# A change to a kernel

A Trainium2 kernel in raw Bass. Each change is traced through the code before it is run; then its result is given, and at the end why.

## The inputs

From the reference program:

~~~python
D_MODEL = 1024
BATCH = 1
SEQ = 512
DEPTH = 2
HEAD_DIM = 64
N_GROUPS = 4
GROUP_WIDTH = D_MODEL // N_GROUPS
D_MIX = N_GROUPS * GROUP_WIDTH
A_Q_HEADS = GROUP_WIDTH // HEAD_DIM
A_KV_HEADS = 2
D_Q_HEADS = GROUP_WIDTH // HEAD_DIM
D_KV_HEADS = 2
B_HEADS = GROUP_WIDTH // HEAD_DIM
C_HEADS = GROUP_WIDTH // HEAD_DIM
CONV_WIDTH = 3
WINDOW = 128
BLOCK = 128
GRID_W = 64
AXIS_DIM = HEAD_DIM // 2
ROPE_THETA = 10000.0
D_FF = 4 * D_MODEL
LN_EPS = 1e-5
RMS_EPS = 1e-6
DN_ALPHA = (2 * DEPTH) ** 0.25
DN_BETA = (8 * DEPTH) ** -0.25
NEG_INF = -1e30
SPLIT_SIZES = (
    A_Q_HEADS * HEAD_DIM, A_KV_HEADS * HEAD_DIM, A_KV_HEADS * HEAD_DIM,
    GROUP_WIDTH, GROUP_WIDTH, GROUP_WIDTH,
    GROUP_WIDTH,
    D_Q_HEADS * HEAD_DIM, D_KV_HEADS * HEAD_DIM, D_KV_HEADS * HEAD_DIM,
)
D_IN_PROJ = 2048
kernel_name = 'hymba_style_hybrid_encoder'
_drawn_inputs = setup_inputs
def setup_inputs(seed: int = 0) -> dict:
    key = jax.random.key(seed)
    ks = jax.random.split(key, 16)
    f32 = jnp.float32
    nrm = lambda k, shape: jax.random.normal(k, shape, dtype=f32)
    return {
        'x': nrm(ks[0], (BATCH, SEQ, D_MODEL)),
        'ln_in_g': 1.0 + 0.02 * nrm(ks[1], (D_MODEL,)),
        'ln_in_b': 0.02 * nrm(ks[2], (D_MODEL,)),
        'w_in': nrm(ks[3], (DEPTH, D_MODEL, D_IN_PROJ)) * D_MODEL ** -0.5,
        'conv_w': nrm(ks[4], (DEPTH, CONV_WIDTH, GROUP_WIDTH)) * CONV_WIDTH ** -0.5,
        'sink': 0.5 * nrm(ks[5], (DEPTH, A_Q_HEADS)),
        'qn_g': 1.0 + 0.02 * nrm(ks[6], (DEPTH, HEAD_DIM)),
        'kn_g': 1.0 + 0.02 * nrm(ks[7], (DEPTH, HEAD_DIM)),
        'grp_g': 1.0 + 0.02 * nrm(ks[8], (DEPTH, D_MIX)),
        'w_out': nrm(ks[9], (DEPTH, D_MIX, D_MODEL)) * (D_MIX ** -0.5) * DN_BETA,
        'ln1_g': 1.0 + 0.02 * nrm(ks[10], (DEPTH, D_MODEL)),
        'ln1_b': 0.02 * nrm(ks[11], (DEPTH, D_MODEL)),
        'w1': nrm(ks[12], (DEPTH, D_MODEL, D_FF)) * (D_MODEL ** -0.5) * DN_BETA,
        'w2': nrm(ks[13], (DEPTH, D_FF, D_MODEL)) * (D_FF ** -0.5) * DN_BETA,
        'ln2_g': 1.0 + 0.02 * nrm(ks[14], (DEPTH, D_MODEL)),
        'ln2_b': 0.02 * nrm(ks[15], (DEPTH, D_MODEL)),
    }
def setup_inputs(seed=0):
    import zlib
    import numpy as np
    out = dict(_drawn_inputs(seed))
    spreads = {}
    factors = {'sink': 8.0, 'qn_g': 8.0, 'kn_g': 8.0, 'grp_g': 5.751}
    for name, (base, spread) in spreads.items():
        noise = np.random.default_rng([zlib.crc32(name.encode()), seed]).standard_normal(out[name].shape)
        drawn = base * np.exp(spread * noise) if base else spread * noise
        out[name] = __import__('jax').numpy.asarray(drawn.astype(out[name].dtype))
    for name, factor in factors.items():
        out[name] = (out[name] * factor).astype(out[name].dtype)
    return out
~~~

## The kernel

This version passes the check below. Parts that the changes do not touch are left out, as marked.

~~~python
import math
from contextlib import ExitStack
import numpy as np
import concourse.bass as bass
from concourse import mybir
F32 = mybir.dt.float32
F32R = mybir.dt.float32r
ALU = mybir.AluOpType
ACT = mybir.ActivationFunctionType
AX_X = mybir.AxisListType.X
P = 128
D_MODEL = 1024
SEQ = 512
DEPTH = 2
HEAD_DIM = 64
GROUP = 256
# ... lines 17 to 26 left out
KT = D_MODEL // P
BANK = 512
BLOCK = 2048
RAW = 2
RING = 4
# ... lines 32 to 49 left out
CHUNK_ADDS = 14
LANDED = (MLP0 // RAW + 2 * CHUNKS, MLP0 // RAW + 3 * CHUNKS)
QK = GROUP + P
QK_HEADS = QK // HEAD_DIM
UNITS = 32
PAIRS = UNITS // 2
HALF = SEQ // 2 + 1
COL_CONV, COL_GRP, COL_HEADS, COL_SINK = 0, 6, 10, 14
N_COLS = 18
PER_LAYER = dict(
    w_hi=MLP0 + CHUNKS * CHUNK_OPERANDS, w_lo=MLP0 + CHUNKS * CHUNK_OPERANDS, w_sum=4 * CHUNKS, gained_hi=3, gained_lo=3, w_hi_part=2 * (PARTS - 1), w_lo_part=2 * (PARTS - 1), products=MLP_G0 + CHUNKS * CHUNK_G,
    turned=4 * TOK, h_hi=4 * TOK, h_lo=4 * TOK,
    stats=6, moments=3, row_sum=5, neg_mean=5, row_square=5, var_ready=8, rstd=8, centred=16, normed=16, rows=32,
    param=32,
    qk_gain=TOK, qk_square=TOK, dv_copied=TOK, qk_sum=TOK, qk_eps=TOK, qk_rstd=1, qk_unit=TOK,
    rope_cos=TOK, folded_even=1, rope_sin=2 * TOK, qk_roped=2 * TOK, tk_copied=2 * TOK, aq_hi=4, aq_lo=4, bu_copied=2,
    conv_step=8, conv_out=2, group_square=4, square_added=2, square_sum=2,
# ... lines 67 to 73 stand in the diff
    return 2 * kv + j
def gain_column(b, j):
    return COL_GRP + 2 + j if b == IN_BLOCKS + 1 else COL_HEADS + 2 * (b - IN_BLOCKS - 2) + j
def unit(u):
    qb, j, kv = (u % 16) // 4, (u // 2) % 2, u % 2
    if u >= 16:
        return True, j, kv, qb, 0, TOK
    return False, j, kv, qb, max(0, qb - 1), min(TOK, qb + 2)
STAGES = 4
# ... lines 83 to 94 stand in the diff
for _g in range(3):
    SIDE_STEPS.update({4 * _g + _t: w_items(_g, _t, _t + 1) for _t in range(TOK) if (_g, _t) != (2, 3)})
SIDE_STEPS[3] = [("s", 1)] + SIDE_STEPS[3]
SIDE_STEPS.update({11: [("w", 2, 3, 0)], 12: [("w", 2, 3, 1)], 13: [("w", 3, 0, 0)], 14: [("w", 3, 0, 1)],
                   15: w_items(3, 1, 2), 16: w_items(3, 2, 4)})
SIDE = sum((SIDE_STEPS[_step] for _step in sorted(SIDE_STEPS)), [])
FIRST_OF = {}
for _step in sorted(SIDE_STEPS):
    FIRST_OF[_step] = sum(len(SIDE_STEPS[_s]) for _s in SIDE_STEPS if _s < _step)
def sides_of(step):
    return range(FIRST_OF[step], FIRST_OF[step] + len(SIDE_STEPS[step])) if step in SIDE_STEPS else ()
def kind_before(k, kind):
    return sum(s[0] == kind for s in SIDE[:k])
def adds_before(k):
    return kind_before(k, "w")
def last_add(k):
    return max([adds_before(i) + 1 for i in range(k) if SIDE[i][0] == "w" and SIDE[i][2:] == SIDE[k][2:]], default=0)
def build(nc, x_in, w_in, cols_in, rows_in, qk_gain_in, rope_in, dist_in, dft_in, head_dft_in, ident_first_in, out):
    ctx = ExitStack()
    with ctx:
        sems = {}
# ... lines 116 to 120 left out
        def place(name, shape, dt=F32, at=None):
            size = 4 * math.prod(shape[1:])
            offset = top[0] if at is None else at
            t = nc.alloc_sbuf_tensor_at(name, list(shape), dt, offset=offset)
            if at is None:
                top[0] += (size + 31) // 32 * 32
                assert top[0] <= nc.sbuf_usable_end, (name, top[0])
            return t, offset
        x, _ = place("x", [P, TOK, D_MODEL])
        h_hi, at_hi = place("h_hi", [P, KT, SEQ], F32R)
        h_lo, at_lo = place("h_lo", [P, KT, SEQ], F32R)
        mix_hi, _ = place("mix_hi", [P, KT, SEQ], F32R, at=at_hi)
        mix_lo, _ = place("mix_lo", [P, KT, SEQ], F32R, at=at_lo)
        w_raw, _ = place("w_raw", [P, RAW, BLOCK])
        w_hi, _ = place("w_hi", [P, RING, BLOCK], F32R)
        w_lo, _ = place("w_lo", [P, RING, BLOCK], F32R)
        hid_hi, at_hid = place("hid_hi", [P, HALF_KT, 7, HALF_TOK], F32R)
        hid_lo, _ = place("hid_lo", [P, HALF_KT, 7, HALF_TOK], F32R)
        w_third, at_third = place("w_third", [P, BLOCK])
        rest = [at_hid]
        def share(name, shape, dt=F32):
            t, _ = place(name, shape, dt, at=rest[0])
            rest[0] += 4 * math.prod(shape[1:])
            assert rest[0] <= at_third
            return t
        tk = share("tk", [P, TOK, GROUP + P])
        qkr = share("qkr", [P, TOK, QK])
        dv = share("dv", [P, TOK, P])
        dq_odd = share("dq_odd", [P, 2, SEQ], F32R)
        ak_twice, _ = place("ak_twice", [P, TOK, GROUP], at=rest[0])
        dq = share("dq", [P, 2, SEQ])
        dq_lo, _ = place("dq_lo", [P, 2, SEQ], F32R, at=rest[0] - 4 * 2 * SEQ)
        dk_twice, _ = place("dk_twice", [P, TOK, GROUP], at=rest[0])
        dk_lo = share("dk_lo", [P, 2, SEQ], F32R)
        pT_even = share("pT_even", [P, 2, BANK])
        y, at_y = place("y", [P, 2, SEQ])
        at_bz = rest[0] + 4 * (STAGES - 1) * BANK
# ... lines 158 to 164 stand in the diff
        dk_hi, _ = place("dk_hi", [P, 2, SEQ], F32R, at=at_hid + 4 * TOK * (GROUP + P))
        co, _ = place("co", [P, 2, SEQ], F32, at=at_lo + 4 * 4 * SEQ)
        ak_hi, _ = place("ak_hi", [P, 2, SEQ], F32R, at=at_hi + 4 * 6 * SEQ)
        ak_lo, _ = place("ak_lo", [P, 2, SEQ], F32R, at=at_lo + 4 * 6 * SEQ)
        sqg, _ = place("sqg", [P, 2, SEQ], F32, at=at_y)
        at_sqd = rest[0]
        sqd = share("sqd", [P, 2, QK])
        rope_a = share("rope_a", [P, QK])
        rope_b = share("rope_b", [P, QK])
        even, _ = place("even", [P, 2, GROUP], F32, at=at_sqd + 4 * 2 * QK)
        freq, _ = place("freq", [P, 2, BANK], F32, at=at_sqd)
        head_square, _ = place("head_square", [P, GROUP], F32, at=at_sqd)
        sine, _ = place("sine", [P, 2, SEQ - HALF], F32, at=at_sqd + 4 * 2 * BANK)
        rows, at_rows = place("rows", [P, 2 * D_MODEL])
        aq, _ = place("aq", [P, 2, 2, SEQ], F32R, at=at_rows)
        hid_sum, _ = place("hid_sum", [P, 4, HALF_TOK], F32, at=at_rows)
        qk_gain, _ = place("qk_gain", [P, QK])
        cols, _ = place("cols", [P, N_COLS])
        pT_odd, _ = place("pT_odd", [P, 2, BANK], F32, at=rest[0])
        pT = (pT_even, pT_odd)
        folded = share("folded", [P, TOK, GROUP])
        dist = share("dist", [P, 3 * P])
        dft, _ = place("dft", [P, TOK // 2, SEQ], F32, at=at_third)
        rope, _ = place("rope", [P, 2, TOK, HEAD_DIM], F32, at=at_third + 4 * (TOK // 2) * SEQ)
        head_dft, _ = place("head_dft", [P, 2, P], F32, at=at_third + 4 * ((TOK // 2) * SEQ + 2 * TOK * HEAD_DIM))
        ident_first, _ = place("ident_first", [P, P + 2 * KT])
        ident, first = ident_first[:, 0:P], ident_first[:, P:P + 2 * KT]
        ones, _ = place("ones", [P, 1])
        half_neg, _ = place("half_neg", [P, TOK * QK_HEADS])
        bn, _ = place("bn", [P, TOK, 2, 6])
        moments, _ = place("moments", [P, TOK, 2])
        row_sum, _ = place("row_sum", [P, 5])
        neg_mean, _ = place("neg_mean", [P, 5])
        row_square, _ = place("row_square", [P, 5])
        var_eps, _ = place("var_eps", [P, TOK])
        rstd, _ = place("rstd", [P, TOK])
        qk_ss, _ = place("qk_ss", [P, TOK, QK_HEADS])
        qk_r, _ = place("qk_r", [P, TOK, QK_HEADS])
        mean_sq, _ = place("mean_sq", [P, 4, TOK])
        group_r, _ = place("group_r", [P, 4, TOK])
        neg_mx, _ = place("neg_mx", [P, 2])
        p_sum, _ = place("p_sum", [P, 2, 4])
        inv, _ = place("inv", [P, 2, 4])
        bank = [ctx.enter_context(nc.psum_tensor(f"bank{i}", [P, BANK], F32)) for i in range(8)]
# ... lines 209 to 220 left out
        last_scaled = sem("last_scaled")
        last_normed = sem("last_normed")
        for name in PER_LAYER:
            sem(name)
        out_written = sem("out_written")
        def twice(heads):
            return heads.rearrange("p (h d) -> p h d", h=2).unsqueeze(2).to_broadcast([P, 2, 2, HEAD_DIM])
        def at_(l, name, n):
            return l * PER_LAYER[name] + n
        def wait(eng, l, name, n):
            eng.wait_ge(sems[name], at_(l, name, n))
        def turn_bank(which, t, half):
            return bank[2 * t + half if which else 4 + half]
        def first_row(which, half):
            return bank[(2, 6)[which] + half]
        def turned_half(which, t, half):
# ... lines 237 to 243 stand in the diff
            return l * PER_LAYER["w_lo"] + c * CHUNK_OPERANDS + (MLP0 + i)
        def raw_of(i):
            if i in (B22, B21, CHUNK_OPERANDS + W0):
                return w_third[:]
            return w_raw[:, 1 if i in (W1, W3, T3, CHUNK_OPERANDS + W1) else 0, :]
        block = ctx.enter_context(nc.Block())
        @block.sync
        def _(sp):
            def load_weights(b, half):
                c = slice(half * BLOCK // 2, (half + 1) * BLOCK // 2)
                sp.dma_start(w_raw[:, b, c], w_in[b, :, c]).then_inc((w_half_landed, w_landed)[half][b], 16)
            def load_tile(t):
                sp.dma_start(x[:, t, :], x_in[t]).then_inc(x_landed[t], 16)
            for n in range(2):
                c = slice(n * BANK, (n + 1) * BANK)
                sp.dma_start(x[:, 0, c], x_in[0, :, c]).then_inc(x_half_landed[n], 16)
# ... lines 260 to 327 left out
        def _(pe):
# ... lines 329 to 372 left out
            for l in range(DEPTH):
# ... lines 374 to 390 left out
                def weights_low(t, kts):
                    for kt in kts:
# ... lines 393 to 395 left out
                        done = pe.matmul(dst, t_hi, m_lo, start=False, stop=kt == KT - 1)
                        if kt == KT - 1:
                            done.then_inc(sems["products"], 1)
# ... lines 399 to 468 left out
                def scores(u):
                    in_d, j, kv, qb, k0, k1 = unit(u)
# ... lines 471 to 476 left out
                    if u >= 2:
                        wait(pe, l, "probs", u - 1)
                    q, k = slice(qb * P, (qb + 1) * P), slice(k0 * P, k1 * P)
                    both = (dq_even, dq_odd)[kv][:, j, q] if in_d else aq[:, kv, j, q]
                    dst = bank[u % 2][:, 0:(k1 - k0) * P]
# ... lines 482 to 499 left out
                def side(k):
# ... lines 501 to 516 left out
                    elif item[0] == "w":
# ... lines 518 to 520 left out
                        if g == 0:
                            wait(pe, l, "mix_lo", 2)
                        elif g == 1:
                            wait(pe, l, "fourier_lo", 2)
                        else:
                            wait(pe, l, "mix_lo", 2 + 4 * (g - 2) + t + 1)
                        for j in range(2):
                            c = 2 * g + j
                            last = three(b[:], mix_hi[:, c, t * P:(t + 1) * P], mix_lo[:, c, t * P:(t + 1) * P],
                                         *w_cols(IN_BLOCKS + g, j, D_MODEL, n * BANK, BANK), j == 0, j == 1)
                        last.then_inc(sems["products"], 1)
                def turn_stream(t):
                    name, n = {1: ("prob_copied", UNITS), 2: ("mix_lo", 10), 3: ("added", 32)}[t]
                    wait(pe, l, name, n)
                    turn_half(l, 1, t, 0)
                    turn_half(l, 1, t, 1)
                for ct in range(2):
                    wait(pe, l, "freq_copied", ct + 1)
                    done = 0
                    for which, n, at in ((0, HALF // 2 + 1, 0), (1, HALF // 2 - 1, HALF + 1), (0, HALF // 2, 1), (1, HALF // 2, HALF)):
                        last = pe.matmul(bank[4 + ct][:, at:at + 2 * n - 1:2], head_dft[:, which, :],
                                         freq[:, ct, done:done + n], start=True, stop=True)
                        done += n
                    last.then_inc(sems["mixed"], 1)
                side(0)
                def sum_quad(q):
                    wait(pe, l, "out_square_added", q + 1)
                    pe.matmul(bank[4 + q % 2][:, GROUP:GROUP + 1], head_square[:, 0:P], ones[:], start=True, stop=True)\
                      .then_inc(sems["quad_sum"], 1)
                def turn_probs(u):
                    _, _, _, _, k0, k1 = unit(u)
                    wait(pe, l, "scaled_odd" if u % 2 else "scaled_even", u // 2 + 1)
                    if u >= 2:
                        wait(pe, l, "prob_copied", u - 1)
                    else:
                        wait(pe, l, "k_lo", 2 + u + 1)
                    for i in range(k1 - k0):
                        last = pe.transpose(bank[2 + u % 2][:, i * P:(i + 1) * P], stage[:, u % STAGES, i * P:(i + 1) * P], ident)
                    last.then_inc(sems["prob_turned"], 1)
                def take_values(p):
                    in_d, j, _, _, k0, k1 = unit(2 * p)
                    wait(pe, l, "prob_copied", 2 * p + 2)
                    if p == 0:
# ... lines 564 to 569 stand in the diff
                            v = dv[:, k0 + i, d] if in_d else tk[:, k0 + i, 2 * P + kv * HEAD_DIM:2 * P + (kv + 1) * HEAD_DIM]
                            done = pe.matmul(bank[4 + (p // 2) % 2][d, j * P:(j + 1) * P], v, pT[p % 2][:, kv, i * P:(i + 1) * P],
                                             start=(i == 0), stop=(i == k1 - k0 - 1))
                            if i == k1 - k0 - 1:
                                done.then_inc(sems["attended"], 1)
                for p in range(PAIRS):
                    for u in pair(p):
                        if u >= 2:
                            scores(u)
                    for k in sides_of(p):
                        side(k)
                    if p >= 3 and p % 2:
                        take_values(p - 3)
                        take_values(p - 2)
                    for u in pair(p - 1):
                        turn_probs(u)
                    if quad_high_in(p) is not None:
                        sum_quad(quad_high_in(p))
                wait(pe, l, "probs", UNITS)
                turn_half(l, 1, 0, 0)
                turn_half(l, 1, 0, 1)
                for u in pair(PAIRS - 1):
                    turn_probs(u)
                take_values(PAIRS - 2)
                take_values(PAIRS - 1)
                sum_quad(6)
                last_sides = list(sides_of(PAIRS))
# ... lines 597 to 614 left out
                def half_product(a, b, dst, t, kt, first):
# ... lines 616 to 621 left out
                    done = pe.matmul(bank[dst + t][:], s_lo, m_hi, start=False, stop=stop, skip_group_check=goes_on)
                    if kt == HALF_KT - 1:
                        done.then_inc(sems["products"], 1)
                def halves(c, last_chunk):
# ... lines 626 to 641 left out
                    for a, b, dst, first, n in ((S2, T2, 6, False, 1), (S4, B22, 4, False, 3), (A12, B21, 2, True, None),
                                                (S3, T3, 6, False, 5), (A22, T4, 6, False, 11)):
                        operand_ready(c, b)
                        for t in range(2):
                            if n is not None:
# ... lines 647 to 682 left out
        def _(act):
            act.dma_start(ident_first[:], ident_first_in).then_inc(ident_landed, 16)
            def split_part(l, b, part, raw=None):
                c = slice(part * PART, (part + 1) * PART)
                done = act.copy(w_hi[:, b % RING, c], (w_raw[:, b % RAW, :] if raw is None else raw)[:, c])
                done.then_inc(sems["w_hi" if part == PARTS - 1 else "w_hi_part"], 1)
            def split(l, b, released=None):
                act.wait_ge(w_landed[b % RAW], l * (16 * LANDED[b % RAW]) + 16 * (b // RAW + 1))
                if released is not None:
                    wait(act, l, "products", released)
                act.copy(w_hi[:, b % RING, :], w_raw[:, b % RAW, :]).then_inc(sems["w_hi"], 1)
            def split_gained_half(l, b, j, released):
# ... lines 695 to 697 left out
                act.activation(w_hi[:, b % RING, c], w_raw[:, b % RAW, c], ACT.Copy, scale=cols[:, g:g + 1])\
                   .then_inc(sems["w_hi" if j else "gained_hi"], 1)
            def stream_high(l, which, t, half):
                wait(act, l, "turned", 8 * which + 2 * t + half + 1)
                src, dst = turned_half(which, t, half)
                act.copy(h_hi[dst], src).then_inc(sems["h_hi"], 1)
# ... lines 704 to 740 left out
            with act.Fori(0, DEPTH) as l:
# ... lines 742 to 746 left out
                for t in range(TOK):
# ... lines 748 to 750 left out
                    act.activation(sqd[:, t % 2, :], bank[t][:, 0:QK], ACT.Square).then_inc(sems["qk_square"], 1)
# ... lines 752 to 754 left out
                for t in range(TOK):
                    wait(act, l, "products", 4 + t + 1)
                    act.copy(tk[:, t, :], bank[4 + t][:, 0:GROUP + P]).then_inc(sems["tk_copied"], 1)
                    act.copy(ak_twice[:, t, :].rearrange("p (h c d) -> p h c d", h=2, c=2),
                             twice(bank[4 + t][:, GROUP + P:BANK])).then_inc(sems["tk_copied"], 1)
                split(l, 6, 8)
                split(l, 7, 8)
                for j in range(2):
                    wait(act, l, "products", 8 + j + 1)
                    for kv in range(2):
                        own = slice(kv * HEAD_DIM, (kv + 1) * HEAD_DIM)
                        act.activation(aq[own, kv, j, :], bank[j][own, :], ACT.Copy, scale=HEAD_DIM ** -0.5).then_inc(sems["aq_hi"], 1)
# ... lines 767 to 774 left out
                def square(j, src):
                    act.activation(sqg[:, j, :], src, ACT.Square).then_inc(sems["group_square"], 1)
                def mix_high(g, j, src):
                    c = 2 * g + j
                    act.activation(mix_hi[:, c, :], src, ACT.Copy, scale=cols[:, COL_GRP + c:COL_GRP + c + 1]).then_inc(sems["mix_hi"], 1)
                def exponents(u):
                    in_d, j, kv, qb, k0, k1 = unit(u)
                    n = (k1 - k0) * P
# ... lines 783 to 785 left out
                    if in_d:
                        wait(act, l, "prob_turned", u - STAGES + 1)
                        act.activation(stage[:, u % STAGES, 0:n], bank[u % 2][:, 0:n], ACT.Exp, bias=bias,
                                       accum_out=p_sum[:, quad, i:i + 1]).then_inc(sems["probs"], 1)
                    else:
                        act.activation(stage[:, u % STAGES, 0:n + 1], stage[:, u % STAGES, 0:n + 1], ACT.Exp, bias=bias,
                                       accum_out=p_sum[:, quad, i:i + 1]).then_inc(sems["probs"], 1)
# ... lines 793 to 797 left out
                for j in range(2):
                    wait(act, l, "qk_turned", 2 + j + 1)
                    act.activation(dq[:, j, :], bank[j][:], ACT.Copy, scale=HEAD_DIM ** -0.5).then_inc(sems["dq_copied"], 1)
                wait(act, l, "conv_out", 2)
                square(1, bo[:, 1, :])
                def copy_frequencies(ct):
                    wait(act, l, "freq", ct + 1)
                    wait(act, l, "qk_roped", 2 * TOK)
                    act.copy(freq[:, ct, :], bank[4 + ct][:]).then_inc(sems["freq_copied"], 1)
                copy_frequencies(0)
                wait(act, l, "products", 16)
                mix_high(0, 0, bo[:, 0, :])
                mix_high(0, 1, bo[:, 1, :])
                exponents(0)
                copy_frequencies(1)
                wait(act, l, "qk_turned", 6)
                for kv in range(2):
                    act.copy(dk_hi[:, kv, :], bank[2 + kv][:]).then_inc(sems["k_hi"], 1)
                exponents(1)
# ... lines 817 to 833 stand in the diff
                def split_half(b, half, released):
                    if half == 0:
                        act.wait_ge(w_landed[b % RAW], l * (16 * LANDED[b % RAW]) + 16 * (b // RAW + 1))
                        wait(act, l, "products", released)
                    c = slice(half * BLOCK // 2, (half + 1) * BLOCK // 2)
                    done = act.copy(w_hi[:, b % RING, c], w_raw[:, b % RAW, c])
                    if half == 1:
                        done.then_inc(sems["w_hi"], 1)
                def copy_turned(u):
                    _, _, _, _, k0, k1 = unit(u)
                    wait(act, l, "prob_turned", u + 1)
                    if u >= 4:
                        wait(act, l, "attended", u - 3)
                    act.copy(pT[(u // 2) % 2][:, u % 2, 0:(k1 - k0) * P], bank[2 + u % 2][:, 0:(k1 - k0) * P]).then_inc(sems["prob_copied"], 1)
                def stream_high_tile(t):
                    stream_high(l, 1, t, 0)
                    stream_high(l, 1, t, 1)
                for p in range(PAIRS):
                    if quad_high_in(p) is not None:
                        square_head_out(quad_high_in(p))
                        mix_high_quad(quad_high_in(p))
                    if p >= 1:
                        scale_odd(p - 1)
                    for u in pair(p):
                        if u >= 2:
                            exponents(u)
                    if p in (0, 1):
                        wait(act, l, "fourier_out", p + 1)
# ... lines 862 to 867 stand in the diff
                        j = p // 2 - 1
                        wait(act, l, "mix_lo", 2)
                        wait(act, l, "dq_copied", j + 1)
                        act.copy(dq_even[:, j, :], dq[:, j, :]).then_inc(sems["dq_hi"], 1)
                        act.copy(dq_odd[:, j, :], dq[:, j, :]).then_inc(sems["dq_hi"], 1)
                    if p in (3, 5):
                        split_gained_half(l, 11, (p - 3) // 2, 16)
                    if p in (6, 7):
# ... lines 876 to 887 stand in the diff
                    if i:
                        wait(act, l, "row_square", i)
                    wait(act, l, "added", n_added)
                    act.activation(junk, x[:, t, :], ACT.Copy, accum_out=row_sum[:, i:i + 1]).then_inc(sems["row_sum"], 1)
                    wait(act, l, "row_sum", i + 1)
                    act.activation(neg_mean[:, i:i + 1], row_sum[:, i:i + 1], ACT.Copy, scale=-1.0 / D_MODEL).then_inc(sems["neg_mean"], 1)
# ... lines 894 to 900 stand in the diff
                row_moments(0, 2, 30)
                row_moments(1, 3, 32)
                stream_high_tile(2)
                stream_high_tile(3)
                def chunk(c, last):
                    def squared(m):
                        act.wait_ge(sems["products"], l * PER_LAYER["products"] + c * CHUNK_G + (MLP_G0 + m + 1))
                        if m >= 2:
                            act.wait_ge(sems["hidden_hi"], l * (12 * CHUNKS) + c * 12 + 3 * (m // 2 - 1) + 2)
                            if m % 2 == 0:
                                act.wait_ge(sems["hidden_sum"], l * (16 * CHUNKS) + c * 16 + 4 * (m // 2))
                            else:
                                act.wait_ge(sems["hidden_lo"], l * (12 * CHUNKS) + c * 12 + 3 * (m // 2 - 1) + 2)
                        act.activation(y[:, m % 2, :], bank[m][:], ACT.Relu, scale=ALPHA ** -0.5).then_inc(sems["relu"], 1)
                        act.wait_ge(sems["relu"], l * 32 + c * KT + (m + 1))
                        act.activation(y[:, m % 2, :], y[:, m % 2, :], ACT.Square).then_inc(sems["hidden_square"], 1)
                        act.wait_ge(sems["hidden_square"], l * 32 + c * KT + (m + 1))
                    def first_quarter(i):
# ... lines 919 to 974 left out
            for t in range(TOK - 1):
                act.wait_ge(sems["rstd"], 4 * 2 * DEPTH + t + 1)
                for half in range(2):
                    act.wait_ge(sems["centred"], 8 * 2 * DEPTH + 2 * t + half + 1)
                    c = slice(half * BANK, (half + 1) * BANK)
                    act.activation(x[:, t, c], x[:, t, c], ACT.Copy, scale=rstd[:, t:t + 1]).then_inc(last_scaled, 1)
        @block.vector
        def _(dve):
# ... lines 983 to 1045 left out
            def centre(k, t, moments_done=None, in_banks=False, i=None):
                if moments_done is not None:
                    dve.wait_ge(sems["moments"], moments_done)
                dve.wait_ge(sems["rows"], 16 * k)
                for half in range(2):
                    c = slice(half * BANK, (half + 1) * BANK)
                    row = row_of(0, half, in_banks)
                    if moments_done is None:
                        dve.scalar_tensor_tensor(out=x[:, t, c], in0=x[:, t, c], scalar=neg_mean[:, i:i + 1], in1=row,
                                                 op0=ALU.add, op1=ALU.mult).then_inc(sems["centred"], 1)
                    else:
                        dve.scalar_tensor_tensor(out=x[:, t, c], in0=x[:, t, c], scalar=moments[:, t, 0:1], in1=row,
                                                 op0=ALU.subtract, op1=ALU.mult).then_inc(sems["centred"], 1)
            def scale(k, t, in_banks=False):
                dve.wait_ge(sems["rstd"], 4 * k + (t + 1))
                for half in range(2):
                    dve.wait_ge(sems["centred"], 8 * k + (2 * t + half + 1))
                    c = slice(half * BANK, (half + 1) * BANK)
                    dve.scalar_tensor_tensor(out=x[:, t, c], in0=x[:, t, c], scalar=rstd[:, t:t + 1], in1=row_of(1, half, in_banks),
                                             op0=ALU.mult, op1=ALU.add).then_inc(sems["normed"], 1)
            def first_of_layer(l, t):
                return l * 3 + (4 + t + 1)
            def normalise_first(l, t):
                centre(2 * l + 1, t, first_of_layer(l, t))
                scale(2 * l + 1, t)
            def low_half(l, which, t, half):
                wait(dve, l, "h_hi", 8 * which + 2 * t + half + 1)
                src, dst = turned_half(which, t, half)
                dve.tensor_tensor(h_lo[dst], src, h_hi[dst].bitcast(F32), ALU.subtract).then_inc(sems["h_lo"], 1)
# ... lines 1075 to 1117 left out
            with dve.Fori(0, DEPTH) as l:
# ... lines 1119 to 1140 left out
                for t in range(TOK):
# ... lines 1142 to 1150 left out
                    for f in range(2):
                        sines = rope[:, 1, t, :].rearrange("p (a f m) -> p a f m", a=2, f=2)[:, :, f, :]
                        for_heads = sines.unsqueeze(1).to_broadcast([P, QK_HEADS, 2, m])
                        src = quarters[:, :, 1 - f, :].rearrange("p (h a) m -> p h a m", a=2)
                        dst = turned[:, :, f, :].rearrange("p (h a) m -> p h a m", a=2)
                        dve.tensor_tensor(dst, src, for_heads, ALU.mult).then_inc(sems["rope_sin"], 1)
                    wait(dve, l, "rope_cos", t + 1)
                    wait(dve, l, "rope_sin", 2 * t + 2)
                    dve.tensor_tensor(qkr[:, t, 0:GROUP], rope_a[:, 0:GROUP], rope_b[:, 0:GROUP], ALU.add).then_inc(sems["qk_roped"], 1)
                    dve.tensor_tensor(dk_twice[:, t, :].rearrange("p (h c d) -> p h c d", h=2, c=2),
                                      twice(rope_a[:, GROUP:QK]), twice(rope_b[:, GROUP:QK]), ALU.add).then_inc(sems["qk_roped"], 1)
# ... lines 1162 to 1175 left out
                dve.tensor_tensor(even[:], tk[:, 0:2, 0:GROUP], tk[:, 2:4, 0:GROUP], ALU.add).then_inc(sems["folded_even"], 1)
                dve.tensor_tensor(folded[:, 2:4, :], tk[:, 0:2, 0:GROUP], tk[:, 2:4, 0:GROUP], ALU.subtract).then_inc(sems["folded"], 1)
# ... lines 1178 to 1200 left out
                for kv in range(2):
                    wait(dve, l, "k_hi", kv + 1)
                    dve.tensor_tensor(ak_lo[:, kv, :], bank[2 + kv][:], ak_hi[:, kv, :].bitcast(F32), ALU.subtract)\
                       .then_inc(sems["k_lo"], 1)
                def mix_low(g, j, src):
                    c = 2 * g + j
                    wait(dve, l, "mix_hi", c + 1)
                    dve.scalar_tensor_tensor(out=mix_lo[:, c, :], in0=src, scalar=cols[:, COL_GRP + c:COL_GRP + c + 1],
                                             in1=mix_hi[:, c, :].bitcast(F32), op0=ALU.mult, op1=ALU.subtract).then_inc(sems["mix_lo"], 1)
                def mean_square(dst, src, done):
                    dve.tensor_scalar(dst, src, ALPHA ** 2 / GROUP, ALPHA ** 2 * RMS_EPS, ALU.mult, ALU.add).then_inc(sems["square_mean"], 1)
                def scale_even(p):
                    _, _, _, _, k0, k1 = unit(2 * p)
                    b, i = (p // 2) % 2, 2 * (p % 2)
                    wait(dve, l, "probs", 2 * p + 2)
                    if p >= 4:
# ... lines 1217 to 1231 stand in the diff
                    mean_square(mean_sq[:, g, t:t + 1], bank[4 + q % 2][:, GROUP:GROUP + 1], q)
                def mix_low_quad(q):
                    if q == 0:
                        wait(dve, l, "fourier_lo", 2)
                    wait(dve, l, "mix_hi", 4 + q + 1)
                    src, dst = quad_out(q)
                    dve.tensor_tensor(mix_lo[dst], src, mix_hi[dst].bitcast(F32), ALU.subtract).then_inc(sems["mix_lo"], 1)
                def row_maximum(u):
                    in_d, j, kv, qb, k0, k1 = unit(u)
                    n = (k1 - k0) * P
                    sl = slice(u % 2, u % 2 + 1)
                    wait(dve, l, "scores", u + 1)
                    if u >= 2:
                        wait(dve, l, "probs", u - 1)
                    if not in_d:
                        head = head_of(j, kv)
                        if u >= STAGES:
                            wait(dve, l, "prob_turned", u - STAGES + 1)
                        d0 = (k0 - qb + 1) * P
                        dve.tensor_copy(stage[:, u % STAGES, n:n + 1], cols[:, COL_SINK + head:COL_SINK + head + 1]).then_inc(sems["sink_put"], 1)
                        dve.scalar_tensor_tensor(out=stage[:, u % STAGES, 0:n], in0=dist[:, d0:d0 + n], scalar=2.0 ** (-8.0 * (head + 1) / A_HEADS),
# ... lines 1253 to 1255 left out
                        dve.tensor_reduce(neg_mx[:, sl], stage[:, u % STAGES, 0:n + 1], AX_X, ALU.max, negate=True).then_inc(sems["neg_max"], 1)
# ... lines 1257 to 1262 left out
                def side(k):
# ... lines 1264 to 1269 left out
                    elif item[0] == "w":
# ... lines 1271 to 1279 left out
                        if g == 3:
                            if t < 2:
                                wait(dve, l, "added", adds_before(k) + 1)
                                row_stats(t, n)
                                if n == 1:
                                    variance(t, l * 6 + (8 + 2 * t + 2), first_of_layer(l, t))
# ... lines 1286 to 1296 left out
                for p in range(PAIRS):
                    if quad_mean_in(p) is not None:
                        mean_quad(quad_mean_in(p))
                    if p >= 1:
                        scale_even(p - 1)
                    for u in pair(p):
                        if u >= 2:
                            row_maximum(u)
                        if u % 2 == 0:
                            for k in sides_of(p):
                                if SIDE[k][0] == "s":
                                    side(k)
                    if p == PAIRS - 1:
                        normalise_first(l, 0)
                        scale_even(p)
                    if quad_high_in(p) is not None:
                        mix_low_quad(quad_high_in(p))
# ... lines 1314 to 1328 stand in the diff
                side(last_sides[1])
                stream_low(l, 1, 0)
                mean_quad(7)
                stream_low(l, 1, 1)
                side(last_sides[2])
                side(last_sides[3])
                k = 2 * l + 1
                variance_of_squares(l, 0, 2)
                centre(k, 2, None, False, 0)
                scale(k, 2)
                variance_of_squares(l, 1, 3)
                centre(k, 3, None, False, 1)
                scale(k, 3)
                wait(dve, l, "w_lo", 14)
                stream_low(l, 1, 2)
                stream_low(l, 1, 3)
                def chunk(c, last):
# ... lines 1346 to 1353 left out
                    def other_quarters(i):
                        def sum_(dst, a, b, op, after):
                            if after is not None:
# ... lines 1357 to 1372 left out
                    def add(n):
# ... lines 1374 to 1377 left out
                        dve.wait_ge(sems["added"], l * PER_LAYER["added"] + c * CHUNK_ADDS + (32 if before is None else 32 + before + t + 1))
# ... lines 1379 to 1428 left out
                    with dve.If(l < DEPTH - 1):
                        variance_of_squares(l, 2, 0)
                        centre(k, 0, None, False, 2)
                        scale(k, 0)
                        add(10)
                        variance_of_squares(l, 3, 1)
                        centre(k, 1, None, False, 3)
                        add(11)
                        scale(k, 1)
# ... lines 1438 to 1443 left out
                        centre(k, 2, None, False, 4)
# ... lines 1445 to 1447 left out
                        scale(k, 2)
# ... lines 1449 to 1451 left out
                        centre(k, 3, l * 3 + (6 + 1))
                        stream_low(l + 1, 0, 2)
                        scale(k, 3)
                    with dve.If(l > DEPTH - 2):
                        variance_of_squares(l, 2, 0)
                        centre(k, 0, None, True, 2)
# ... lines 1458 to 1460 left out
                        centre(k, 1, None, True, 3)
# ... lines 1462 to 1466 left out
                        centre(k, 2, l * 3 + (6 + 1), True)
# ... lines 1468 to 1470 left out
                        centre(k, 3, l * 3 + (6 + 2), True)
                        scale(k, 3, True)
# ... lines 1473 to 1476 left out
        def _(pool):
# ... lines 1478 to 1483 left out
            def power(dst, src, n):
                return pool.tensor_tensor(dst, src, half_neg[:, 0:n], ALU.pow)
            def layer_norm_rstd(k, t0=0, t1=TOK):
                for t in range(t0, t1):
                    pool.wait_ge(sems["var_ready"], 4 * k + (t + 1))
                    power(rstd[:, t:t + 1], var_eps[:, t:t + 1], 1).then_inc(sems["rstd"], 1)
# ... lines 1490 to 1503 left out
            layer_norm_rstd(0, 0, 1)
            for part in range(2):
                split_low_part(0, 0, part)
            layer_norm_rstd(0, 1, 2)
# ... lines 1508 to 1511 left out
            layer_norm_rstd(0, 2, 3)
# ... lines 1513 to 1515 left out
            layer_norm_rstd(0, 3)
            for l in range(DEPTH):
                wait(pool, l, "qk_eps", TOK)
                power(qk_r[:].rearrange("p t h -> p (t h)"), qk_ss[:].rearrange("p t h -> p (t h)"), TOK * QK_HEADS)\
                    .then_inc(sems["qk_rstd"], 1)
                for g in range(2):
                    wait(pool, l, "group_square", 2 * g + 2)
                    pool.tensor_tensor(sqg[:, 0, :], sqg[:, 0, :], sqg[:, 1, :], ALU.add).then_inc(sems["square_added"], 1)
                    if g == 1:
                        for j in range(2):
                            wait(pool, l, "mix_hi", 2 + j + 1)
                            pool.tensor_tensor(mix_lo[:, 2 + j, :], co[:, j, :], mix_hi[:, 2 + j, :].bitcast(F32), ALU.subtract)\
                                .then_inc(sems["fourier_lo"], 1)
                    wait(pool, l, "square_mean", g + 1)
                    power(group_r[:, g, :], mean_sq[:, g, :], TOK).then_inc(sems["group_rstd"], 1)
                def dq_low(j):
                    wait(pool, l, "dq_hi", 2 * j + 2)
                    pool.tensor_tensor(dq_lo[:, j, :], dq[:, j, :], dq_even[:, j, :].bitcast(F32), ALU.subtract).then_inc(sems["dq_lo"], 1)
                for q in range(8):
# ... lines 1535 to 1547 stand in the diff
                        dq_low(1)
                        wait(pool, l, "dq_lo", 2)
                        pool.dma_start(dq_even[HEAD_DIM:P, :, :], dq_lo[0:HEAD_DIM, :, :]).then_inc(sems["dq_moved"], 16)
                        pool.dma_start(dq_odd[0:HEAD_DIM, :, :], dq_lo[HEAD_DIM:P, :, :]).then_inc(sems["dq_moved"], 16)
                    if q == 2:
                        wait(pool, l, "w_lo", 12)
                        split_low(l, 12)
                    if q == 3:
                        load_rows(2 * l + 1)
                    if q == 4:
                        split_low(l, 13)
                layer_norm_rstd(2 * l + 1, 2)
                load_params(l + 1)
                wait(pool, l, "hidden_lo", 12 * CHUNKS)
                load_rows(2 * l + 2)
                if l < DEPTH - 1:
                    layer_norm_rstd(2 * l + 2)
# ... lines 1565 to 1570 left out
            layer_norm_rstd(2 * DEPTH, 0, 2)
# ... lines 1572 to 1574 left out
            layer_norm_rstd(2 * DEPTH, 2, 3)
            add_offset(2, 0)
            add_offset(2, 1)
            layer_norm_rstd(2 * DEPTH, 3)
def lay_out(x, ln_in_g, ln_in_b, w_in, conv_w, sink, qn_g, kn_g, grp_g, w_out, ln1_g, ln1_b, w1, w2, ln2_g, ln2_b):
# ... lines 1580 to 1585 left out
    def columns(name, n, perm=None):
        return order[name] + (np.arange(n) if perm is None else perm)
# ... lines 1588 to 1591 left out
    for l in range(DEPTH + 1):
        m = min(l, DEPTH - 1)
        grp = a["grp_g"][m].reshape(4, GROUP)
# ... lines 1595 to 1598 left out
    for l in range(DEPTH):
# ... lines 1600 to 1609 left out
        wo = a["w_out"][l].reshape(4, GROUP, D_MODEL)
# ... lines 1611 to 1660 left out
~~~

## The check

Each version is built for the chip and then run in the instruction-level simulator with its race detector on. The run must end, and the outputs must be finite and agree with the reference within bounds. A version can fail by a data race, a semaphore race, a deadlock, NaN or inf, wrong values, a read of memory that it has not written, or a refusal by the build. The simulator fills memory that was never written with NaN and refuses most reads of bytes that still belong to an earlier tile. The race detector takes semaphore waits and drains, with what follows from them, as order. Queue order serves between TensorE's matmuls and transposes, except in the row-tile case below; on another engine it does not order a compute instruction's write after an earlier compute instruction's read, whatever the distance. It also counts as data races, when nothing orders them, two engines on one PSUM bank and 32-partition quadrant, reads included; two matmuls from different row tiles of one tiling mode into one bank and quadrant; and two Pool instructions in which different Q7 cores both read or both write the same 16 partitions, the cores being counted from each operand's start partition. A wait on an engine's compute instruction covers its earlier compute instructions. Most reads of SBUF or PSUM bytes last written under another tensor's name are refused, padding included.

## Change 1, to the kernel above

~~~diff
--- before.py
+++ after.py
@@ -67,7 +67,7 @@
     mix_hi=12, mix_lo=10, fourier_lo=2, square_mean=10, group_rstd=10,
     qk_turned=6, k_hi=4, k_lo=4, dq_copied=2, dq_hi=4, dq_lo=2, dq_moved=32, freq=2, freq_copied=2, mixed=2, sine_copied=2, folded=3, fourier_step=4, fourier_out=2,
     scores=UNITS, sink_put=16, biased=16, neg_max=UNITS, probs=UNITS,
-    inv_denom=PAIRS, scaled_even=PAIRS, scaled_odd=PAIRS, head_out=8, out_square=8, out_square_added=8, quad_sum=8, prob_turned=UNITS, prob_copied=UNITS, attended=UNITS,
+    inv_denom=PAIRS, scaled_even=PAIRS, scaled_odd=PAIRS, out_square=8, out_square_added=8, quad_sum=8, prob_turned=UNITS, prob_copied=UNITS, attended=UNITS,
     added=4 * 8 + CHUNKS * CHUNK_ADDS, relu=32, hidden_square=32, hidden_sum=16 * CHUNKS, hidden_hi=12 * CHUNKS, hidden_lo=12 * CHUNKS,
 )
 def head_of(j, kv):
@@ -83,12 +83,12 @@
 EARLY = 3
 def pair(p):
     return [u for u in (2 * p, 2 * p + 1) if 0 <= u < UNITS]
-def quad_copied_in(step):
+def quad_taken_in(step):
     return (step - 3) // 2 if step >= 3 and step % 2 else None
 def quad_high_in(step):
-    return quad_copied_in(step - 1)
+    return quad_taken_in(step - 1)
 def quad_mean_in(step):
-    return quad_copied_in(step - 2)
+    return quad_taken_in(step - 2)
 def w_items(g, t0=0, t1=TOK):
     return [("w", g, t, n) for t in range(t0, t1) for n in range(2)]
 SIDE_STEPS = {-1: [("s", 0)]}
@@ -158,7 +158,6 @@
         bz, _ = place("bz", [P, 2, SEQ], F32, at=at_bz)
         stage = share("stage", [P, STAGES, BANK])
         rest[0] = at_bz + 4 * 2 * SEQ
-        head_out, _ = place("head_out", [P, 2, GROUP], F32, at=at_bz + 4 * SEQ)
         at_bo = rest[0]
         bo = share("bo", [P, 2, SEQ])
         dq_even, _ = place("dq_even", [P, 2, SEQ], F32R, at=at_bo)
@@ -237,7 +236,7 @@
             place_in_h = (slice(None), slice(4 * half, 4 * half + 4), slice(t * P, (t + 1) * P))
             return turn_bank(which, t, half)[:].rearrange("p (c n) -> p c n", c=4), place_in_h
         def quad_out(q):
-            src = head_out[:, q % 2, :].rearrange("p (c n) -> p c n", c=2)
+            src = bank[4 + q % 2][:, 0:GROUP].rearrange("p (c n) -> p c n", c=2)
             g, t = 2 + q // 4, q % 4
             return src, (slice(None), slice(2 * g, 2 * g + 2), slice(t * P, (t + 1) * P))
         def operand(l, c, i):
@@ -564,6 +563,7 @@
                         wait(pe, l, "fourier_out", 2)
                     if p % 2 == 0 and p >= 4:
                         wait(pe, l, "square_mean", 2 + p // 2 - 1)
+                        wait(pe, l, "mix_lo", 2 + p // 2 - 1)
                     for i in range(k1 - k0):
                         for kv in range(2):
                             d = slice(kv * HEAD_DIM, (kv + 1) * HEAD_DIM)
@@ -817,17 +817,20 @@
                 for ct in range(2):
                     wait(act, l, "mixed", ct + 1)
                     act.copy(sine[:, ct, :], bank[4 + ct][:, HALF:SEQ]).then_inc(sems["sine_copied"], 1)
+                def scale_unit(u, done):
+                    _, _, _, _, k0, k1 = unit(u)
+                    wait(act, l, "inv_denom", u // 2 + 1)
+                    probs = stage[:, u % STAGES, 0:(k1 - k0) * P]
+                    act.activation(probs, probs, ACT.Copy, scale=inv[:, (u // 4) % 2, u % 4:u % 4 + 1]).then_inc(sems[done], 1)
                 def scale_odd(p):
-                    _, _, _, _, k0, k1 = unit(2 * p + 1)
-                    wait(act, l, "inv_denom", p + 1)
-                    probs = stage[:, (2 * p + 1) % STAGES, 0:(k1 - k0) * P]
-                    b, i = (p // 2) % 2, 2 * (p % 2) + 1
-                    act.activation(probs, probs, ACT.Copy, scale=inv[:, b, i:i + 1]).then_inc(sems["scaled_odd"], 1)
+                    if p == 0:
+                        scale_unit(2 * p, "scaled_even")
+                    scale_unit(2 * p + 1, "scaled_odd")
                 def square_head_out(q):
-                    wait(act, l, "head_out", q + 1)
+                    wait(act, l, "attended", 4 * q + 4)
                     if q >= 1:
                         wait(act, l, "quad_sum", q)
-                    act.activation(head_square[:], head_out[:, q % 2, :], ACT.Square).then_inc(sems["out_square"], 1)
+                    act.activation(head_square[:], bank[4 + q % 2][:, 0:GROUP], ACT.Square).then_inc(sems["out_square"], 1)
                 def mix_high_quad(q):
                     src, dst = quad_out(q)
                     act.copy(mix_hi[dst], src).then_inc(sems["mix_hi"], 1)
@@ -862,6 +865,8 @@
                         wait(act, l, "square_sum", 1)
                         square(p, co[:, p, :])
                         act.copy(mix_hi[:, 2 + p, :], co[:, p, :]).then_inc(sems["mix_hi"], 1)
+                    if p == PAIRS - 1:
+                        scale_odd(p)
                     for u in pair(p - 1):
                         copy_turned(u)
                     if p in (2, 4):
@@ -876,12 +881,11 @@
                         split_half(12, p - 6, 24)
                     if p in (9, 10):
                         split_half(13, p - 9, 32)
-                scale_odd(PAIRS - 1)
+                wait(act, l, "attended", 28)
+                mix_high_quad(6)
+                square_head_out(6)
                 for u in pair(PAIRS - 1):
                     copy_turned(u)
-                wait(act, l, "head_out", 7)
-                mix_high_quad(6)
-                square_head_out(6)
                 stream_high_tile(0)
                 def row_moments(i, t, n_added):
                     junk = y[:].rearrange("p a n -> p (a n)")
@@ -894,7 +898,7 @@
                     wait(act, l, "neg_mean", i + 1)
                     act.activation(junk, x[:, t, :], ACT.Square, bias=neg_mean[:, i:i + 1], accum_out=row_square[:, i:i + 1])\
                        .then_inc(sems["row_square"], 1)
-                wait(act, l, "head_out", 8)
+                wait(act, l, "attended", 32)
                 mix_high_quad(7)
                 square_head_out(7)
                 stream_high_tile(1)
@@ -1217,15 +1221,11 @@
                         wait(dve, l, "scaled_even", p - 3)
                         wait(dve, l, "scaled_odd", p - 3)
                     dve.reciprocal(inv[:, b, i:i + 2], p_sum[:, b, i:i + 2]).then_inc(sems["inv_denom"], 1)
+                    if p == 0:
+                        return
                     wait(dve, l, "inv_denom", p + 1)
                     probs = stage[:, (2 * p) % STAGES, 0:(k1 - k0) * P]
                     dve.tensor_scalar(probs, probs, inv[:, b, i:i + 1], None, ALU.mult).then_inc(sems["scaled_even"], 1)
-                def copy_quad(q):
-                    b = q % 2
-                    wait(dve, l, "attended", 4 * q + 4)
-                    if q >= 2:
-                        wait(dve, l, "out_square", q - 1)
-                    dve.tensor_copy(head_out[:, b, :], bank[4 + b][:, 0:GROUP]).then_inc(sems["head_out"], 1)
                 def mean_quad(q):
                     g, t = 2 + q // 4, q % 4
                     wait(dve, l, "quad_sum", q + 1)
@@ -1314,15 +1314,11 @@
                     for k in sides_of(p):
                         if SIDE[k][0] == "w":
                             side(k)
-                    if quad_copied_in(p) is not None:
-                        copy_quad(quad_copied_in(p))
                     if p in (4, 6):
                         split_gained_half(l, 11, (p - 4) // 2)
-                centre(2 * l + 1, 1, first_of_layer(l, 1))
                 mix_low_quad(6)
-                scale(2 * l + 1, 1)
+                normalise_first(l, 1)
                 mean_quad(6)
-                copy_quad(7)
                 last_sides = list(sides_of(PAIRS))
                 side(last_sides[0])
                 mix_low_quad(7)
@@ -1535,13 +1531,11 @@
                     g, t = q // 4, q % 4
                     if q == 0:
                         dq_low(0)
-                    if q == 6:
-                        layer_norm_rstd(2 * l + 1, 1, 2)
                     wait(pool, l, "out_square", q + 1)
                     pool.tensor_tensor(head_square[:, 0:P], head_square[:, 0:P], head_square[:, P:GROUP], ALU.add)\
                         .then_inc(sems["out_square_added"], 1)
-                    if q == 5:
-                        layer_norm_rstd(2 * l + 1, 0, 1)
+                    if q in (5, 6):
+                        layer_norm_rstd(2 * l + 1, q - 5, q - 4)
                     wait(pool, l, "square_mean", 2 + q + 1)
                     power(group_r[:, 2 + g, t:t + 1], mean_sq[:, 2 + g, t:t + 1], 1).then_inc(sems["group_rstd"], 1)
                     if q == 0:
~~~

### Trace

1. The hunks in order.
 - `PER_LAYER`: `head_out` semaphore removed.
 - `quad_copied_in` renamed `quad_taken_in`, with the same values.
 - The SBUF tensor `head_out` is removed; `quad_out(q)` now returns `bank[4 + q % 2][:, 0:GROUP]`, so it names PSUM banks 4 and 5.
 - `take_values` gains `wait(pe, l, "mix_lo", 2 + p // 2 - 1)`.
 - ACT: `scale_unit` added; pair 0's even unit is scaled on ACT; `square_head_out` waits `attended` and reads the bank; `mix_high_quad` reads the bank through `quad_out`.
 - ACT tail: `scale_odd(15)` moves into step 15; `mix_high_quad(6)` and `square_head_out(6)` precede the last `copy_turned` pair; quad 7 waits `attended` 32.
 - DVE: `scale_even(0)` returns early; `copy_quad` is removed; `normalise_first(l, 1)` follows `mix_low_quad(6)`.
 - Pool: `layer_norm_rstd` of tile 1 moves behind the add at q = 6.

2. Counts for the bank contents. Each `take_values` raises `attended` by 2, and quad q is pairs 2q and 2q+1, so it is whole at 4q+4. The waits are `4 * q + 4`, and 28 and 32 for quads 6 and 7. Those match. The columns are 0:256 of bank 4 + q%2, which j = p%2 and both kv halves fill on 128 partitions.

3. Is the bank overwritten before its readers end? `take_values(2q)` for p >= 4 waits `square_mean` 2+q-1 and `mix_lo` 2+q-1. With q = 2 that is `mix_lo` 3: two earlier increments plus `mix_low_quad(0)`, the previous user of bank 4. With q = 7 it is 8, which is `mix_low_quad(5)` for bank 5. `mix_low_quad` itself waits `mix_hi` 4+q+1, so the ACT copy is covered too. The next quad's writes into the bank are closed by these waits.

4. Does `scaled_even`, now raised by two engines, race? ACT raises it once for unit 0 inside `scale_odd(0)` in step 1, before `exponents(2)` and `exponents(3)`. DVE's first increment, in `scale_even(1)`, waits `probs` 4, raised by `exponents(3)`, a later ACT instruction. The order is fixed. The early return leaves the reciprocal and its `inv_denom` increment, which ACT awaits. The index `inv[:, (u//4)%2, u%4]` gives columns 0 and 1 for units 0 and 1, and (u=31) buffer 1, column 3, equal to the old b, i. Closed.

5. Does the moved `scale_odd(15)` hang? It needs `inv_denom` 16 from `scale_even(15)`, which needs `probs` 32; ACT has issued `exponents(31)` by then. DVE first runs `normalise_first(l, 0)`, which needs `rstd` from Pool at q = 5, after `out_square` 6 from ACT step 14. None of these needs `copy_turned(28)`, still queued behind on ACT. `mix_high_quad(6)` waits `attended` 28, raised by `take_values(12)` and `(13)` in PE step 15, which need `prob_copied` up to 28, all issued by ACT step 14. No cycle among the printed waits.

6. New PSUM use: while quad q sits in bank 4 + q%2, `sum_quad(q)` writes `bank[4 + q % 2][:, GROUP:GROUP + 1]` in the same bank, on all four quadrants. Different columns give no protection: the Trainium skill's PSUM page says a different address in the same bank and quadrant still collides, reads against reads included. Every ACT and DVE read of the bank therefore has to be ordered with that matmul and with the other's reads.

7. ACT copy against `sum_quad`, middle trip q = 2, step 8. ACT runs `square_head_out(2)`, `mix_high_quad(2)`, `scale_odd(7)`. PE runs `turn_probs(14)`, `turn_probs(15)`, then `sum_quad(2)`. `turn_probs(15)` waits `scaled_odd` 8, raised by `scale_odd(7)`, behind the `mix_high_quad(2)` copy. So that copy has ended before the matmul.

8. DVE `mix_low_quad(2)` against `sum_quad(2)`, same step. DVE order: `scale_even(7)`, `row_maximum(16)`, `(17)`, `mix_low_quad(2)`, side additions. PE's waits reach `scaled_even` 8, before the bank read, and `out_square_added` 3, which comes from ACT's square and Pool's add. Neither covers `mix_low_quad(2)`. A PE `side` item of this step might wait on an addition that follows it; those bank waits are in left-out lines, so the tail, which has no such item, decides.

9. Tail, quad 6, bank 4. PE after step 15: `probs` 32, `turn_half` of tile 0 (its waits are left out; it concerns tile 0's normalisation), `turn_probs(30)` and `(31)`, `take_values(14)` with `square_mean` 8 and `mix_lo` 8, `take_values(15)`, `sum_quad(6)` with `out_square_added` 7. `mix_low_quad(6)` raises `mix_lo` to 9, so the 8 does not reach it. Tile 0's `normalise_first(l, 0)` is in DVE step 15, earlier than `mix_low_quad(6)`. Pool's add for q = 6 follows `square_mean` 8, from `mean_quad(5)` in step 15, also earlier. Conversely, `mix_low_quad(6)` waits only `mix_hi` 11, and nothing of `quad_sum` 7. So DVE's read of bank 4 and PE's write to bank 4 are unordered on the printed waits.

10. A second pair in the tail: ACT now issues `mix_high_quad(6)` and then `square_head_out(6)`, both reading bank 4. `mix_low_quad(6)` on DVE waits `mix_hi` 11, raised by the first of the two. Is the square covered? A wait covers earlier instructions of that engine, and the square is later. The square waits `attended` 28 and `quad_sum` 6, neither of which comes after `mix_low_quad(6)`. Both reads can run together in bank 4, all quadrants. The same holds for quad 7 in bank 5: `mix_high_quad(7)`, then `square_head_out(7)`, with `mix_low_quad(7)` released by `mix_hi` 12. Inside the loop the square comes first, so there `mix_hi` covers it. The former source was SBUF `head_out`, where two readers had no bank to collide in.

11. Remaining places. `head_square` is rewritten only after `quad_sum` q. ACT and DVE may read PSUM, and `mix_low_quad` takes one PSUM input and one SBUF input. Pool touches only SBUF. The moved tile 1 `layer_norm_rstd` still precedes the `square_mean` wait at q = 6; `normalise_first(l, 1)` needs it, and it needs `out_square` 7, which hangs on ACT's square with no wait on DVE's later work.

12. Weighing: values and counts line up and no cycle appears. The bank discipline fails: DVE's `mix_low_quad(6)` is unordered with ACT's `square_head_out(6)` and with PE's `sum_quad(6)` in bank 4, and quad 7 repeats the read pair. The missing order does not depend on values, so the race detector is expected to report a PSUM bank conflict.

Verdict before the run: it fails with a data race (chance of passing: 6 in 100).

### Result

The version failed with a data race.

~~~text
PsumBankConflict: PSUM bank conflict (core 0): PE WRITE(bank4) and the earlier DVE READ(bank4) both use PSUM bank 4, partitions 0-31, and nothing orders them: the earlier instruction is DVE instruction #167 and engine PE is only synchronized with DVE instructions through #160.
Prior Instruction I-7492 : DVE TensorTensor wait:S[mix_hi]>=R[DVE_tmp_7489] out=[dt.float32r@mix_lo_53_set+2048:[[4096, 128], [512, 2], [1, 128]]] in=[dt.float32@bank4_set:[[512, 128], [1, 256]], dt.float32@mix_hi_52_set+2048:[[4096, 128], [512, 2], [1, 128]]] op=AluOpType.subtract  update:S[mix_lo]++1
Current Instruction I-1343 :  PE Matmult wait:S[out_square_added]>=1 out=[dt.float32@bank4_set+256:[[512, 128], [1, 1]]] in=[dt.float32@ones_99_set:[[1, 128], [1, 1]], dt.float32@head_square_85_set:[[256, 128], [1, 128]]] start_tensor_calc=True stop_tensor_calc=True tile_size=(128, 128) tile_position=(0, 0)  update:S[quad_sum]++1
~~~

## Trying a fix

Step 8 holds the fault: I-1343 is `sum_quad(0)`, held by `out_square_added` 1; I-7492 is `mix_low_quad(0)`, DVE #167, while PE knows DVE through #160, both in bank4. `sum_quad` must await `mix_lo`; step 10's ACT/DVE tail reads need the loop's order too.

~~~diff
--- before.py
+++ after.py
@@ -545,4 +545,5 @@
                 def sum_quad(q):
                     wait(pe, l, "out_square_added", q + 1)
+                    wait(pe, l, "mix_lo", 2 + q + 1)
                     pe.matmul(bank[4 + q % 2][:, GROUP:GROUP + 1], head_square[:, 0:P], ones[:], start=True, stop=True)\
                       .then_inc(sems["quad_sum"], 1)
@@ -883,6 +884,6 @@
                         split_half(13, p - 9, 32)
                 wait(act, l, "attended", 28)
+                square_head_out(6)
                 mix_high_quad(6)
-                square_head_out(6)
                 for u in pair(PAIRS - 1):
                     copy_turned(u)
@@ -900,6 +901,6 @@
                        .then_inc(sems["row_square"], 1)
                 wait(act, l, "attended", 32)
+                square_head_out(7)
                 mix_high_quad(7)
-                square_head_out(7)
                 stream_high_tile(1)
                 row_moments(0, 2, 30)
@@ -1321,6 +1322,6 @@
                 mean_quad(6)
                 last_sides = list(sides_of(PAIRS))
+                mix_low_quad(7)
                 side(last_sides[0])
-                mix_low_quad(7)
                 side(last_sides[1])
                 stream_low(l, 1, 0)
~~~

`mix_lo` 2+q+1 puts `sum_quad(q)` behind DVE's read, and with the square first, `mix_hi` covers both ACT reads. The new risk is a cycle: `sum_quad(7)` stands in left-out lines, so `mix_low_quad(7)` goes ahead of `side(last_sides[0])`, which may need a later PE product; its own inputs need PE only through `sum_quad(6)`. A left-out wait that used `mix_lo` 10 to cover that side is the remaining doubt. Chance of passing: 82 in 100.

The patched version passed the check.

The pass bears out the reading: both orders close their conflicts, though no hunk was run alone and the patched version was not run on a chip. The patch cures the fault and keeps the change. It gives up the overlap of `mix_low_quad(q)` with `sum_quad(q)`. Moving `mix_low_quad(7)` is a precaution about left-out lines, not shown to be needed. The `mix_lo` wait in `take_values(2q)` is now redundant: `sum_quad(q - 2)`, earlier on PE, already awaits `mix_lo` q + 1.

## Why change 1 failed

The rule is in the check's text: two engines on one PSUM bank and quadrant need an order, columns notwithstanding. In the kernel before the change only `copy_quad` read the quad's result from the bank; `mix_low_quad` read SBUF, and `head_out` led to the square and so to `sum_quad`.

The hazard is real on a chip: the PSUM page of the Trainium skill says that a TensorE write and a VectorE read that overlap in one bank and quadrant raise `PSUM_COLLISION`, and that colliding reads mostly get wrong data. Whether these two would overlap in time was not tried on a chip.

The trace in hindsight. The verdict before the run was right. Steps 6, 8 and 9 reached the cause. The run met the pair at quad 0 in the loop, whereas the trace rested on quad 6 in the tail.

Step 8 left the loop open over the left-out `side` waits; the result settles that they do not order the pair at quad 0. Step 9 noted that the `turn_half` waits are left out; no run reported the tail pair.

Step 10's second fault, ACT's square after `mix_high_quad(6)` or `(7)` beside DVE's read, was never reported by a run. The patched version does not have it: `square_head_out` now comes first, so `mix_hi` 11 and 12 cover it.

To carry over. When an SBUF copy of a PSUM result is removed and its readers go to the bank, check every reader for an order with each other engine's access to that bank and quadrant, a matmul into other columns included. A wait on one reader's result does not cover another engine's reader, unless that reader is itself ordered before the one awaited, as ACT's reads are here through `mix_hi`.
